# A change to a kernel

A Trainium2 kernel in Tile. Each change is traced through the code before it is run; then its result is given, and at the end why.

## The inputs

From the reference program:

~~~python
D_MODEL = 1024
BATCH = 1
SEQ = 128
DEPTH = 1
DEC_BATCH = 1
DEC_SEQ = 1024
PAST_LEN = 128
GRID_W = 64
GLA_HEADS = 4
GLA_DK = D_MODEL // 16
GLA_DV = D_MODEL // 8
GLA_LOWRANK = 16
GLA_GATE_NORM = 16.0
HGRN_HEADS = 4
HGRN_EXPAND = D_MODEL // 8
HGRN_DV = D_MODEL // 8
GLA_KW = GLA_HEADS * GLA_DK
GLA_VW = GLA_HEADS * GLA_DV
HGRN_KW = HGRN_HEADS * HGRN_EXPAND
HGRN_VW = HGRN_HEADS * HGRN_DV
IN_SIZES = (GLA_KW, GLA_KW, GLA_VW, GLA_VW, 2 * GLA_LOWRANK, HGRN_KW, 2 * HGRN_KW, HGRN_VW, HGRN_VW)
IN_WIDTH = GLA_KW * 2 + GLA_VW * 2 + 2 * GLA_LOWRANK + HGRN_KW * 3 + HGRN_VW * 2
FFN_HIDDEN = ((8 * D_MODEL // 3 + 127) // 128) * 128
CONV_W = 3
CHUNK = 16
EPS = 1e-6
kernel_name = 'hybrid_gla_hgrn2_diffusion_step'
_drawn_inputs = setup_inputs
def setup_inputs(seed: int = 0) -> dict:
    key = jax.random.key(seed)
    ks = jax.random.split(key, 24)
    n = lambda i, shape: jax.random.normal(ks[i], shape, jnp.float32)
    return {
        'x_prompt': n(0, (BATCH, SEQ, D_MODEL)),
        'x_sample': n(1, (DEC_BATCH, DEC_SEQ, D_MODEL)),
        'state_gla': 0.5 * n(2, (DEC_BATCH, DEPTH, 2, GLA_HEADS, GLA_DK, GLA_DV)),
        'state_hgrn': 0.5 * n(3, (DEC_BATCH, DEPTH, 2, HGRN_HEADS, HGRN_EXPAND, HGRN_DV)),
        'c': n(4, (DEC_BATCH, D_MODEL)),
        'c_ctx': n(5, (D_MODEL,)),
        'w_ada': 0.5 * D_MODEL ** -0.5 * n(6, (DEPTH, D_MODEL, 6 * D_MODEL)),
        'b_ada': 0.02 * n(7, (DEPTH, 6 * D_MODEL)),
        'norm1': 1.0 + 0.02 * n(8, (DEPTH, D_MODEL)),
        'norm2': 1.0 + 0.02 * n(9, (DEPTH, D_MODEL)),
        'w_in': D_MODEL ** -0.5 * n(10, (DEPTH, D_MODEL, IN_WIDTH)),
        'w_gla_up': GLA_LOWRANK ** -0.5 * n(11, (DEPTH, 2, GLA_LOWRANK, GLA_KW)),
        'b_gla': 0.1 * n(12, (DEPTH, 2, GLA_KW)),
        'hgrn_lb': 0.5 * n(13, (DEPTH + 1, 2, HGRN_KW)),
        'gla_norm': 1.0 + 0.02 * n(14, (DEPTH, GLA_DV)),
        'hgrn_norm': 1.0 + 0.02 * n(15, (DEPTH, HGRN_DV)),
        'w_out': D_MODEL ** -0.5 * n(16, (DEPTH, D_MODEL, D_MODEL)),
        'w_ffn_up': D_MODEL ** -0.5 * n(17, (DEPTH, D_MODEL, 2 * FFN_HIDDEN)),
        'ffn_conv': (CONV_W * CONV_W) ** -0.5 * n(18, (DEPTH, CONV_W, CONV_W, 2 * FFN_HIDDEN)),
        'b_ffn_conv': 0.02 * n(19, (DEPTH, 2 * FFN_HIDDEN)),
        'w_ffn_down': FFN_HIDDEN ** -0.5 * n(20, (DEPTH, FFN_HIDDEN, D_MODEL)),
        'final_norm': 1.0 + 0.02 * n(21, (D_MODEL,)),
    }
def setup_inputs(seed=0):
    import zlib
    import numpy as np
    out = dict(_drawn_inputs(seed))
    spreads = {}
    factors = {'state_gla': 8.0,
     'state_hgrn': 7.513,
     'norm2': 8.0,
     'gla_norm': 8.0,
     'hgrn_norm': 8.0,
     'b_ffn_conv': 8.0,
     'final_norm': 2.749}
    for name, (base, spread) in spreads.items():
        noise = np.random.default_rng([zlib.crc32(name.encode()), seed]).standard_normal(out[name].shape)
        drawn = base * np.exp(spread * noise) if base else spread * noise
        out[name] = __import__('jax').numpy.asarray(drawn.astype(out[name].dtype))
    for name, factor in factors.items():
        out[name] = (out[name] * factor).astype(out[name].dtype)
    return out
~~~

## The kernel

This version passes the check below. Parts that the changes do not touch are left out, as marked.

~~~python
from contextlib import ExitStack, nullcontext
from itertools import chain
import concourse.bass as bass
import concourse.tile as tile
from concourse import mybir
from concourse._compat import with_exitstack
F32 = mybir.dt.float32
F32R = mybir.dt.float32r
BF16 = mybir.dt.bfloat16
U8 = mybir.dt.uint8
AF = mybir.ActivationFunctionType
ALU = mybir.AluOpType
PSUM = bass.MemoryType.PSUM
DRAM = bass.MemoryType.DRAM
P = 128
D = 1024
NS = 1024
NT = 1152
NTILE = 9
KT = 8
BL = 384
NHID = 22
NPAIR = 11
# ... lines 24 to 29 stand in the diff
EPS = 1e-6
def aps(t, off, dims, p0=0, p1=P):
    b = t[p0:p1, off : off + 1]
    return bass.AP(b.tensor, b.offset, [list(b.ap[0])] + [list(d) for d in dims])
def flat(t):
    n = len(t.shape)
    if n == 2:
        return t
    names = " ".join("abcdef"[: n - 1])
    return t.rearrange(f"p {names} -> p ({names})")
@with_exitstack
def kernel_body(ctx: ExitStack, tc: tile.TileContext, ins, outs, stop=None):
    nc = tc.nc
    y_prompt, y_sample, new_gla, new_hgrn = outs
    def pool(stack, name, bufs, space=None, side=None):
        kw = {} if space is None else {"space": space}
        if side is not None:
            kw["side"] = side
        return stack.enter_context(tc.tile_pool(name=name, bufs=bufs, reuse_waits="tile", **kw))
    mm = nc.tensor.matmul
    anchor = {}
    def after(key):
        return tc.issue_after(anchor[key].ins) if key in anchor else nullcontext()
# ... lines 53 to 61 left out
    low_masks = mixc.tile([P, NLOW, LB], U8, name="low_masks")
# ... lines 63 to 67 left out
    scr_merged = [[dram.tile([P, 2, 2, BL], F32, name=f"scr_m{p}_{b}") for b in range(3)] for p in range(4)]
# ... lines 69 to 79 left out
    slots = {"w": [wpa], "raw": [rawp], "n": 0, "fixed": None, "raws": [], "hold": False, "held": []}
# ... lines 81 to 83 left out
    def next_raw():
        slots["raws"].append(slots["raws"].pop(0))
        return slots["raws"][-1]
    def load_w(srcs, shape, eng):
        if slots["fixed"]:
            raw = next_raw()
            hi, lo = slots["fixed"].pop(0)
            slots["fixed"].append((hi, lo))
        else:
            wp = turn("w")
            raw = turn("raw").tile([P] + shape, F32, name="raw", tag="raw")
            hi = wp["h"].tile([P] + shape, F32R, name="wh", tag="wh")
            lo = wp["l"].tile([P] + shape, F32R, name="wl", tag="wl")
        if isinstance(srcs, (list, tuple)):
            n = shape[-1] // len(srcs)
            for i, src in enumerate(srcs):
                anchor["load"] = nc.sync.dma_start(raw[..., i * n : (i + 1) * n], src)
        else:
            anchor["load"] = nc.sync.dma_start(raw, srcs)
        def split():
            nc.scalar.activation(hi, raw, AF.Copy)
            split_lo(eng, lo, raw, hi)
        if slots["hold"]:
            slots["held"].append(split)
# ... lines 108 to 141 left out
    def seq_cols(c):
        seq.append((1, lambda: w_cols(w_in, c, nc.gpsimd)))
    def seq_wide(c):
        seq.append((2, lambda: w_wide(w_in, [c], nc.gpsimd)))
    stored = set()
    def seq_w_out(*fs):
        for f in fs:
            stored.add(len(seq))
            seq.append((1, lambda f=f: split_w_out(f)))
# ... lines 151 to 177 left out
    seq.append((1, held_cols))
    n_in = len(seq)
    for f in (0, 1, 2, 7):
        seq.append((1, lambda f=f: reload_w_out(f)))
    seq.append((1, lambda: reload_w_out(0)))
# ... lines 183 to 198 left out
    def seq_product(p):
        for j in range(NPAIR):
            seq.append((1, lambda j=j: load_pair(p, j)))
    for p in (1, 2, 6):
        seq_product(p)
    seq.append((0, lambda: split_prompt()))
    for f in range(NHID):
        seq.append((1, lambda f=f: w_rows(w_down, f, nc.vector)))
# ... lines 207 to 209 left out
    def prefetch_w(limit=99):
        slots = 0
        k = pos["used"]
        while k < pos["end"] and slots + seq[k][0] <= min(limit, pos["slots"]):
            slots += seq[k][0]
            if k >= pos["issued"]:
                pos["got"].append(seq[k][1]())
# ... lines 217 to 222 left out
            prefetch_w()
        pos["used"] += 1
        return pos["got"][pos["used"] - 1]
    def next_ws(n):
        prefetch_w()
        pos["used"] += n
        return pos["got"][pos["used"] - n : pos["used"]]
    es_ps1 = ExitStack()
    ps_mm = pool(es_ps1, "ps_mm", 2, PSUM)
    ps_lv = pool(es_ps1, "ps_lv", 2, PSUM)
    ps_x = pool(es_ps1, "ps_x", 1, PSUM)
    ps_o = pool(es_ps1, "ps_o", 2, PSUM)
    ps_a = pool(es_ps1, "ps_a", 1, PSUM)
# ... lines 236 to 242 stand in the diff
    xp = pool(es0, "x", 3)
    tp = pool(es0, "t", 7)
    crow = rowp.tile([16, P], F32, name="crow")
    nc.sync.dma_start(crow[0:8, :], ins["c_ctx"].rearrange("(k p) -> k p", p=P))
    nc.sync.dma_start(crow[8:16, :], ins["c"].rearrange("o (k p) -> (o k) p", p=P))
    nc.sync.dma_start(ident, ins["ident"])
    modr = {}
    def load_bias(gi, g):
        nc.vector.memset(modr[g], 0.0)
        t = modr[g][:, :]
        pitch = list(t.ap[0])[0]
        for v in range(2):
            dst = bass.AP(t.tensor, t.offset + v * pitch, [[32 * pitch, 4], [1, 512]])
# ... lines 256 to 264 left out
    def ada_mm(ps, piece, kt, js):
        for i, j in enumerate(js):
            mm(
                ps[32 * j : 32 * j + 32, :],
# ... lines 269 to 275 left out
    def ada_finish(g, ps):
        nc.vector.tensor_tensor(modr[g], ps, modr[g], op=ALU.add)
# ... lines 278 to 304 left out
    def rstd_of(sq_pool, x, tag, junk=None):
        if junk is None:
# ... lines 307 to 310 left out
        anchor["pow"] = nc.gpsimd.tensor_tensor(st[:, 1:2], st[:, 0:1], mhalf[:, 0:1], op=ALU.pow)
# ... lines 312 to 326 left out
    for i in range(2):
        ps = (ps_a, ps_mm)[i].tile([2 * 32, 512], F32, name="ada", tag=("ada", "mm")[i])
        psA.append(ps)
        for kt in range(KT):
# ... lines 331 to 334 left out
            for j in range(2):
                mm(
                    ps[32 * j : 32 * j + 32, :],
# ... lines 338 to 390 left out
    def modulate(g, xns, s, b, hi, lo, psum, tpool, lo_eng, each=None, t_act=(), kts=range(KT)):
        for kt in kts:
# ... lines 393 to 397 left out
            parts = [(0, BL, 1)] if g < 2 else [(0, 2 * P, 1), (2 * P, BL, 0)]
            for c0, c1, v in parts:
                if kt in t_act:
                    nc.scalar.activation(
                        t[:, c0:c1], pt[:, c0:c1], AF.Identity, scale=s(kt, v), bias=b(kt, v)
                    )
                    continue
# ... lines 405 to 408 left out
            for (c0, c1, hp_), (_, _, lp_) in zip(h_, l_):
                nc.scalar.activation(hp_, t[:, c0:c1], AF.Copy)
                split_lo(lo_eng[kt % len(lo_eng)], lp_, t[:, c0:c1], hp_)
            if each is not None:
                each(kt, t)
    h1h = [[hp.tile([P, BL], F32R, name=f"h1h{k}", tag="h") for _ in range(3)] for k in range(KT)]
    h1l = [[hp.tile([P, BL], F32R, name=f"h1l{k}", tag="h") for _ in range(3)] for k in range(KT)]
    def proj_d(w, b):
        hi, lo = w
        ps = ps_mm.tile([P, BL], F32, name="mm", tag="mm")
        n = 0
        for kt in range(KT):
            for a, h in ((hi, h1h), (hi, h1l), (lo, h1h)):
                mm(ps, a[:, kt, :], h[kt][b], start=(n == 0), stop=(n == 23))
                n += 1
        return ps
    def new_pj(nm):
        return pjp.tile([P, BL], F32, name=nm, tag="pj")
    def evac(ps, nm, scale=1.0):
        t = new_pj(nm)
        nc.scalar.activation(t, ps, AF.Copy, scale=scale)
        return t
    first_q, first_k = {}, {}
    for g in (2, 1, 0):
# ... lines 433 to 436 left out
        plr = ps_mm.tile([P, BL], F32, name="mm", tag="mm")
        parts_lr = []
        def lr_part(kt, t):
            parts_lr.append((kt, t))
# ... lines 441 to 443 left out
            while parts_lr:
                kt, t = parts_lr.pop()
                j = kt % 4
                with tc.issue_after(last.ins) if last is not None else nullcontext():
                    last = mm(
# ... lines 449 to 455 left out
        for i in range(2):
            if g == 2 and i == 1:
                ada_first(1)
            modulate(
# ... lines 460 to 465 left out
                ((ps_o, "o"), (ps_lv, "lv")),
# ... lines 467 to 473 left out
        nc.scalar.activation(lrs, plr, AF.Copy)
# ... lines 475 to 483 left out
            first_k[1] = evac(proj_d(wk, 1), "kj")
            first_q[0] = evac(proj_d(wq, 0), "qj", 0.125)
            first_k[0] = evac(proj_d(wk, 0), "kj")
    mraw = wap_.tile([P, 7, P], F32, name="mraw", tag="wa")
    nc.sync.dma_start(mraw, ins["masks"])
    nc.vector.tensor_copy(masks, mraw)
    for j in range(0, P, LB):
        nc.vector.tensor_copy(low_masks[j : j + LB], mraw[j : j + LB, 0:NLOW, j : j + LB])
    es0.close()
    s2 = const.tile([P, KT, 2], F32, name="s2")
    b2 = const.tile([P, KT, 2], F32, name="b2")
    gate1, conv_c, last_head, w_late, again = {}, [], [], {}, {}
    vp = pool(es1, "v", 4)
# ... lines 497 to 504 stand in the diff
    sm = pool(es1, "small", 4)
    BN = [slice(b * BL, (b + 1) * BL) for b in range(3)]
    ORDER = (2, 1, 0)
    T_ORDER = (6, 7, 8, 3, 4, 5, 0, 1, 2)
    def proj_d_steps(w, b, done):
        hi, lo = w
        ps = ps_mm.tile([P, BL], F32, name="mm", tag="mm")
        n = 0
        for kt in range(KT):
            for a, h in ((hi, h1h), (hi, h1l), (lo, h1h)):
                anchor["fill"] = mm(ps, a[:, kt, :], h[kt][b], start=(n == 0), stop=(n == 23))
                n += 1
            if kt == KT - 1:
                done(ps)
            yield 3 * BL
    def proj_t_steps(w, t, done):
        ps = ps_mm.tile([P, 2 * P], F32, name="mm", tag="mm")
        ts_ = slice(t % 3 * P, (t % 3 + 1) * P)
        n = 0
        for kt in range(KT):
            hi, lo = w[kt // 4]
            for h, a in ((h1h, hi), (h1h, lo), (h1l, hi)):
                anchor["fill"] = mm(
                    ps, h[kt][t // 3][:, ts_], a[:, kt % 4, :], start=(n == 0), stop=(n == 23)
                )
                n += 1
            if kt == KT - 1:
                done(ps)
            yield 3 * 2 * P
    def cols_steps(into, nm, scale=1.0):
        w = next_w()
        for b in ORDER:
            def done(ps, b=b):
                into[b] = evac(ps, nm, scale)
            yield from proj_d_steps(w, b, done)
    def v_steps(into):
        w = next_w()
        vs = [vp.tile([P, NTILE, P], F32, name="v", tag="v") for _ in range(2)]
        into.extend(vs)
        for t in T_ORDER:
            def done(ps, t=t):
                for i in range(2):
                    nc.scalar.activation(vs[i][:, t, :], ps[:, i * P : (i + 1) * P], AF.Copy)
            yield from proj_t_steps(w, t, done)
    def g_steps(into, norm_col):
        w = next_w()
        for b in range(3):
            def done(ps, b=b):
                g = new_pj("g")
                with after("exp"):
                    anchor["sigmoid"] = nc.scalar.activation(g, ps, AF.Sigmoid)
                nc.vector.scalar_tensor_tensor(
                    g, ps, vcol[:, norm_col : norm_col + 1], g, op0=ALU.mult, op1=ALU.mult
                )
                into[b] = g
            yield from proj_d_steps(w, b, done)
    D_COLS, V_COLS = 9 * KT * BL, 3 * NTILE * KT * 2 * P
# ... lines 562 to 564 left out
    for n in range(6):
        u = Group()
        u.gla = n < 2
        u.hd = n - 2
        u.tau = n
        u.heads = [(0, 64), (64, P)] if u.gla else [(0, P)]
        u.q, u.k, u.f, u.bb = {}, {}, {}, {}
        u.v, u.g = [], [{} for _ in u.heads]
        u.tot, u.res, u.stf, u.stb = {}, {}, {}, {}
        groups.append(u)
# ... lines 575 to 578 left out
    def fill_steps():
        early = []
        for f in range(2):
            early.append(qp.tile([P, 2, BL], F32R, name="me", tag="Q"))
# ... lines 583 to 586 left out
        conv_c.append(late.tile([P, 396], F32, name="convc"))
# ... lines 588 to 613 left out
        with tc.issue_after(held.ins):
            ws[2] = next_w()
        nc.sync.dma_start(wos[4].bitcast(F32), scr_wo[4])
        ms.append(load_merged(0, 3))
        ws.update({f: (t[:, 0, :], t[:, 1, :]) for f, t in wos.items()})
# ... lines 619 to 628 left out
        for b in range(2):
            if b == 1:
                ms = [load_merged(b, p) for p in range(4)]
            for i in range(3):
                t = 3 * b + i
                xs = flat(vp.tile([P, NTILE, P], F32, name="v", tag="v"))
# ... lines 635 to 637 left out
                for half, f in FIRST if t == 0 else [(half, f) for half in range(2) for f in range(7)]:
                    cs = slice(half * 512, (half + 1) * 512)
                    if f == 0:
                        pss[half] = ps_mm.tile([P, 512], F32, name="mm", tag="mm")
                    ps = pss[half]
                    for n, (a, wi) in enumerate(((0, 0), (0, 1), (1, 0))):
                        lhs = early[f][:, a, ts_] if b == 0 and f < 2 else ms[f // 2][:, f % 2, a, ts_]
                        anchor["fill"] = mm(ps, lhs, ws[f][wi][:, cs], start=(f + n == 0), stop=(f == 6 and n == 2))
                    if f == 6:
                        e = evp.tile([P, 512], F32, name="ev", tag="ev")
                        nc.vector.tensor_tensor(e, ps, gate[:, cs], op=ALU.mult)
                        nc.vector.tensor_tensor(e, e, xs[:, cs], op=ALU.add)
                        nc.gpsimd.dma_start(scr_pre[t][:, cs], e)
                    yield 3 * 512
                if t == 0:
                    cv = ins["ffn_conv"].rearrange("o a b (k p) -> (o a b k) p", p=P)
                    cr = flat(vp.tile([P, NTILE, P], F32, name="v", tag="v"))
# ... lines 655 to 662 left out
                if t == 4:
                    pos["end"] = n_in + 4
                    w_late.update({f: ws[f] for f in range(1, 7)})
# ... lines 666 to 668 left out
    parts = [(v_steps, (groups[0].v,), V_COLS)]
    pairs = {}
    def part_cols(into, nm, scale=1.0):
        parts.append((cols_steps, (into, nm, scale), D_COLS))
    def part_v(into):
        parts.append((v_steps, (into,), V_COLS))
    def part_g(n):
        u = groups[n]
        for i in range(len(u.heads)):
            parts.append((g_steps, (u.g[i], col["gla_norm" if u.gla else "hgrn_norm"]), D_COLS))
# ... lines 679 to 691 left out
    parts.append((fill_steps, (), FILL_COLS))
    def all_steps():
        for fn, args, _ in parts:
            yield from fn(*args)
    GOALS = [0] + [c * D_COLS for c in (5.5, 11.5, 18.1, 23.7, 28.6)] + [30 * D_COLS + FILL_COLS - REST_COLS]
    wupp = pool(es1, "wup", 1)
    def start_group(u):
        if u.gla:
# ... lines 700 to 708 left out
        for d, st, c in ((0, u.stf, 0), (1, u.stb, 7)):
            st[c] = stp.tile([P, P], F32, name="st", tag="st")
            nc.sync.dma_start(st[c], src[d])
    def gates(u, b):
        fb = fbp.tile([P, 2, BL], F32, name="fb", tag="fb")
        k = kp.tile([P, 2, BL], F32, name="k", tag="k")
        if u.gla:
# ... lines 716 to 718 left out
            for d in range(2):
                ps = ps_o.tile([P, BL], F32, name="o", tag="o")
                mm(ps, u.wup[:, d, :], lrs, start=True, stop=True)
                bc = vcol[:, col["b_gla"] + 2 * d + u.tau : col["b_gla"] + 2 * d + u.tau + 1]
                first = nc.scalar.activation(k[:, d, :], ps, AF.Abs, bias=bc)
                pss.append(ps)
                bcs.append(bc)
            with tc.issue_after(first.ins), after("sigmoid"):
                ld = nc.scalar.preload_act_table_set("natural_log_exp_and_others")
            with tc.issue_after(ld.ins):
                for d in range(2):
                    a = k[:, d, :]
                    f = fb[:, 1 - d, :]
                    nc.scalar.activation(a, a, AF.Exp, scale=-1.0)
# ... lines 733 to 735 left out
                    anchor["exp"] = nc.scalar.activation(f, f, AF.Exp, scale=1.0 / 16.0)
            nc.scalar.activation(k[:, 0, :], u.k[b], AF.Copy)
            nc.vector.tensor_copy(k[:, 1, :], u.k[b])
            return fb, k, u.k[b]
        for i, src in ((1, u.f[b]), (0, u.bb[b])):
# ... lines 741 to 743 left out
            with after("exp"):
                nc.scalar.activation(fb[:, i, :], src, AF.Sigmoid)
                nc.scalar.activation(k[:, dd, :], src, AF.Sigmoid, scale=-1.0)
            nc.vector.tensor_scalar(fb[:, i, :], fb[:, i, :], oc, lc, op0=ALU.mult, op1=ALU.add)
            nc.vector.tensor_scalar(k[:, dd, :], k[:, dd, :], oc, None, op0=ALU.mult)
        k0 = flat(sp.tile([P, 3, P], F32, name="k0", tag="S"))
        nc.gpsimd.tensor_tensor(k0, k[:, 0, :], k[:, 1, :], op=ALU.add)
        return fb, k, k0
    def levels(u, b, fb, k, k0):
        q = u.q[b]
        Q = qp.tile([P, 2, BL], F32, name="Q", tag="Q")
        Qf_, kf_, ff_ = flat(Q), flat(k), flat(fb)
        nc.vector.tensor_tensor(Q, fb, q.unsqueeze(1).to_broadcast([P, 2, BL]), op=ALU.mult)
        S = [sp.tile([P, 3, P], F32, name="S", tag="S") for _ in u.heads]
        SL = [S_[:, :, 0:LB] for S_ in S]
        u.res[b] = (S, Q)
        def halves(lev):
            return 1 << lev, BL >> (lev + 1)
        def mixed(src, lev):
            h, NB = halves(lev)
            t = mp.tile([P, BL], F32, name="m15", tag="m15")
            nc.scalar.activation(
                aps(t, 0, [[2 * h, NB], [h, 2], [1, h]]), aps(src, 0, [[2 * h, NB], [BL + h, 2], [1, h]]), AF.Copy
            )
            return t
        def update(lev):
            h, NB = halves(lev)
            mix = [[BL + h, 2], [2 * h, NB], [1, h]]
            qm = aps(Qf_, 0, mix)
            nc.vector.tensor_tensor(qm, qm, aps(ff_, 2 * h - 1, [[BL - h, 2], [2 * h, NB], [0, h]]), op=ALU.mult)
            km = aps(kf_, 0, mix)
            nc.vector.tensor_tensor(
                km, km, aps(ff_, BL + 2 * h - 1, [[-(BL + h), 2], [2 * h, NB], [0, h]]), op=ALU.mult
            )
            t2 = aps(ff_, 2 * h - 1, [[BL, 2], [2 * h, NB]])
            nc.vector.tensor_tensor(t2, t2, aps(ff_, h - 1, [[BL, 2], [2 * h, NB]]), op=ALU.mult)
        def queries(lev, src, i, j, r0, r1):
            c = i * P + j * LB
            if lev < NLOW:
                h = 1 << max(lev, 0)
                if src is not Q:
                    return src[r0:r1, c : c + LB]
                return aps(Qf_, c, [[2 * h, LB // (2 * h)], [BL + h, 2], [1, h]], r0, r1)
            w = LB << (lev - NLOW)
            o = 1 - j * LB // w % 2
            c = i * P + j * LB // (2 * w) * 2 * w + o * w
            return (src[r0:r1, o] if src is Q else src[r0:r1])[:, c : c + w]
        def burst(*parts):
            widths = [LB << max(lev - NLOW, 0) for lev, _, _ in parts]
            pss = [ps_lv.tile([P, 3 * sum(widths)], F32, name="lv", tag="lv") for _ in u.heads]
            strips, at = [], 0
            for w in widths:
                strips.append([ps[:, at : at + 3 * w].rearrange("p (i n) -> p i n", i=3) for ps in pss])
                at += 3 * w
            last = anchor.get("paced")
            with tc.high_priority(offset=BURST_AHEAD):
                for (lev, keys, src), got in zip(parts[::-1], strips[::-1]):
                    for i in range(3):
                        for j in range(P // LB):
                            js = slice(j * LB, (j + 1) * LB)
                            for ps, (r0, r1) in zip(got, u.heads):
                                with tc.issue_after(last.ins) if last is not None else nullcontext():
                                    last = mm(
                                        ps[js, i, :],
                                        keys[r0:r1, i * P + j * LB : i * P + (j + 1) * LB],
                                        queries(lev, src, i, j, r0, r1),
                                        start=True,
                                        stop=True,
                                        skip_group_check=True,
                                    )
            return strips, last
        def keep(lev, strip):
            for S_, SL_, ps in zip(S, SL, strip):
                if lev < NLOW:
                    nc.vector.copy_predicated(SL_, low_masks[:, lev : lev + 1, :].to_broadcast([P, 3, LB]), ps)
                    continue
                w = LB << (lev - NLOW)
                n = P // w
                nc.vector.copy_predicated(
                    S_.rearrange("p i (j n) -> p i j n", j=n),
# ... lines 824 to 854 stand in the diff
        for i in (2, 1, 0):
            c = 3 * b + i
            need = [d for d in range(2) if not (d == 0 and c == 7) and not (d == 1 and c == 0)]
            yield "keys", 0
            pku = ps_x.tile([P, 4, P], F32, name="x", tag="x")
            pk, pu = pku[:, 0:2, :], pku[:, 2:4, :]
            for d in need:
                nc.tensor.transpose(pk[:, d, :], k[:, d, i * P : (i + 1) * P], ident)
            kts = ktp.tile([P, 2, P], F32, name="kt", tag="kt")
            d0, d1 = need[0], need[-1] + 1
            nc.scalar.activation(kts[:, d0:d1, :], pk[:, d0:d1, :], AF.Copy)
            yield "product", 0
            for d in need:
                for v, (r0, r1) in zip(u.v, u.heads):
                    anchor["mm"] = mm(pu[r0:r1, d, :], kts[:, d, r0:r1], v[:, c, :], start=True, stop=True, skip_group_check=True)
            if c == 8:
                for d in range(2):
                    o = stp.tile([P, P], F32, name="st", tag="st")
                    nc.scalar.activation(o, pu[:, d, :], AF.Copy)
                    nc.gpsimd.dma_start(u.new(d), o)
            else:
                if 0 in need:
                    u.stf[c + 1] = stp.tile([P, P], F32, name="st", tag="st")
                    nc.scalar.activation(u.stf[c + 1], pu[:, 0, :], AF.Copy)
                if 1 in need:
                    u.stb[c - 1] = stp.tile([P, P], F32, name="st", tag="st")
# ... lines 881 to 893 left out
    def out_first(u, i, b):
        r0, r1 = u.heads[i]
        S, Q = u.res[b][0][i], u.res[b][1]
        po = ps_o.tile([P, 3, P], F32, name="o", tag="o")
        for j in range(3):
# ... lines 899 to 901 left out
            anchor["mm"] = mm(o, S[:, j, :], u.v[i][:, c, :], start=True, stop=(c == 8))
            if c < 8:
                mm(o, Q[r0:r1, 1, cs], u.stf[c][r0:r1, :], start=False, stop=False)
                anchor["mm"] = mm(o, Q[r0:r1, 0, cs], u.stb[c][r0:r1, :], start=False, stop=True)
        return out_norm(u, po)
    def out_norm(u, po):
        on = (pjp if u is groups[5] else op_).tile([P, 3, P], F32, name="on", tag="pj" if u is groups[5] else "on")
# ... lines 909 to 913 left out
        for j in range(3):
            nc.scalar.activation(on[:, j, :], po[:, j, :], AF.Copy, scale=ss[:, 1, j : j + 1])
        return on
    def out_inter(u, b):
        Q = u.res[b][1]
        pos_ = [ps_o.tile([P, 3, P], F32, name="o", tag="o") for _ in u.heads]
        for j in range(2 if b == 2 else 3):
            c = 3 * b + j
            for d, st in ((1, u.stf[c]), (0, u.stb[c])):
                for po, (r0, r1) in zip(pos_, u.heads):
                    anchor["mm"] = mm(
                        po[:, j, :],
                        Q[r0:r1, d, j * P : (j + 1) * P],
# ... lines 927 to 932 left out
    def out_scores(u, b, pos_):
        for S_, v, po in zip(u.res[b][0], u.v, pos_):
            for j in range(3):
                anchor["mm"] = mm(
                    po[:, j, :], S_[:, j, :], v[:, 3 * b + j, :], start=False, stop=(j == 2), skip_group_check=True
# ... lines 938 to 940 left out
    def out_second(u, i, b, on):
# ... lines 942 to 944 left out
        rs = flat(on)
        nc.vector.tensor_tensor(rs, pt, u.g[i][b], op=ALU.mult)
        if u is groups[5]:
            nc.scalar.activation(last_head[b][:, 0, :], rs, AF.Copy)
            split_lo(nc.vector, last_head[b][:, 1, :], rs, last_head[b][:, 0, :])
            return
        if u is groups[2] or u is groups[4]:
            hi = flat(vp.tile([P, NTILE, P], F32R, name="hi", tag="v"))[:, 0:BL]
# ... lines 953 to 955 left out
        nc.scalar.activation(hi, rs, AF.Copy)
        split_lo(nc.vector, lo, rs, hi)
        f = 2 * u.tau + i if u.gla else 4 + u.hd
        for j, part in enumerate((hi, lo)):
            nc.gpsimd.dma_start(scr_merged[f // 2][b][:, f % 2, j, :], part.bitcast(F32))
        merged_done.add((f, b))
    def out_steps(u):
        if u.gla:
            for b, (first, second) in enumerate(((7, 9), (10, 12), (15, 17)) if u.tau == 0 else ((9, 11), (12, 14), (15, 17))):
                yield "half", first
                pos_ = out_inter(u, b)
                yield "full", first
                ons = out_scores(u, b, pos_)
                for i, on in enumerate(ons):
                    yield "full", second
                    out_second(u, i, b, on)
            return
        before = None
        for b in range(3):
            yield "full", 3 + b
            on = out_first(u, 0, b)
            if before is not None:
                yield "full", 4 + b
                out_second(*before)
            before = (u, 0, b, on)
        yield "full", 7
        out_second(*before)
    class Steps:
        def __init__(self, it):
            self.it = it
            self.next = next(it, None)
        def step(self, kind, slot=99):
            if self.next is None or self.next[0] != kind or self.next[1] > slot:
                return False
            self.next = next(self.it, None)
            return True
        def drain(self):
            while self.next is not None:
                self.step(self.next[0])
# ... lines 995 to 997 left out
    def ada_load(spare=False):
        if ada_todo:
            g, kt, half = ada_todo.pop(0)
            if spare:
                piece = flat(vp.tile([P, NTILE, P], F32, name="v", tag="v"))[:, 0:1024]
                piece = piece.rearrange("p (j n) -> p j n", j=4)
            else:
                piece = rawp.tile([P, 4, 256], F32, name="raw", tag="raw")
# ... lines 1006 to 1008 left out
            ada_open.append((g, kt, half, piece))
    def ada_product():
# ... lines 1011 to 1015 left out
        for j in range(4):
            mm(
# ... lines 1018 to 1024 left out
        if kt == KT - 1 and half == 1:
            modr[g] = rawp.tile([P, 512], F32, name="modr", tag="raw")
            load_bias("ABC".index(g), g)
            nc.vector.tensor_tensor(modr[g], ada_ps[g], modr[g], op=ALU.add)
            nc.gpsimd.dma_start(scr_mod[g], modr[g])
    def drain(it):
        for _ in it:
            pass
    steps, streamed = all_steps(), 0
    def stream(goal, after):
        nonlocal streamed
        while streamed < goal:
            with tc.issue_after(after.ins) if after is not None else nullcontext():
                got = next(steps, None)
# ... lines 1039 to 1046 stand in the diff
        if n == 0:
            start_group(u)
            ready = gates(u, 2)
        if n == 5:
            anchor.pop("paced")
        for bi, b in enumerate(ORDER):
            fb, k, k0 = ready
# ... lines 1054 to 1066 stand in the diff
                    if b > 0:
                        ready = gates(u, b - 1)
                    else:
# ... lines 1070 to 1076 stand in the diff
                                while slots["held"]:
                                    slots["held"].pop(0)()
                        outs_.step("full", at)
                        if part == 1:
# ... lines 1081 to 1087 stand in the diff
            states = Steps(state_steps(u, b, k))
        outs_.drain()
        outs_ = Steps(out_steps(u))
    tail = 0
    for it in (states, outs_):
        while it.next is not None:
            it.step(it.next[0])
            tail += 1
            stream(GOALS[6] + REST_COLS * tail / 13, anchor["mm"])
    drain(steps)
    while ada_todo or ada_open:
        ada_load()
        ada_product()
    ran = {}
    def run(eng, fn):
        if ran.get("free"):
            return fn()
        with tc.issue_after(ran[eng].ins) if eng in ran else nullcontext():
            ran[eng] = fn()
    UP0 = ("11", "12", "21", "22", "s1", "s2", "s4", "s3")
    def prepare_up():
# ... lines 1109 to 1119 left out
        def split(nm, place, keep):
            hi = fbp.tile([P, 512], F32R, name="up_hi", tag="fb")
            lo = fbp.tile([P, 512], F32R, name="up_lo", tag="fb") if keep else r[place].bitcast(F32R)
            run("act", lambda: nc.scalar.activation(hi, r[place], AF.Copy))
            run("dve", lambda: split_lo(nc.vector, lo, r[place], hi))
# ... lines 1125 to 1141 left out
    es1.close()
# ... lines 1143 to 1147 left out
    pos.update(end=n_out, slots=2)
# ... lines 1149 to 1175 left out
    def gate_bc(t, js, v):
        for half, j in enumerate(js):
            pt = ps_p.tile([P, 512], F32, name="x", tag="x")
            rr = 32 * j + v
            run("pe", lambda: mm(pt, ident[:, rr : rr + 1].to_broadcast([P, P]), modr["B"], start=True, stop=True))
            run("act", lambda: nc.scalar.activation(t[:, half * 512 : (half + 1) * 512], pt, AF.Copy))
    def scaled(kt, v, dst, src):
        if kt % 2:
            run("act", lambda: nc.scalar.activation(
                dst, src, AF.Identity, scale=s2[:, kt, v : v + 1], bias=b2[:, kt, v : v + 1]
# ... lines 1186 to 1197 left out
    def half_hi(nm, n, raw):
        run("act", lambda: nc.scalar.activation(HB["h"][nm][:, :, pieces[n]], raw, AF.Copy))
# ... lines 1200 to 1235 left out
    def norm(t):
        if t > 4:
            new_xn(t)
        run("act", lambda: nc.scalar.activation(xns[t], xts[t], AF.Copy, scale=sts[t][:, 1:2]))
# ... lines 1240 to 1273 left out
    def modulate_prompt(kt):
        run("act", lambda: nc.scalar.activation(
            again["p"][:, kt, :], turned["p", kt // 4][:, kt % 4, :], AF.Identity, scale=s2[:, kt, 0:1], bias=b2[:, kt, 0:1]
        ))
    def head7(t):
        us[t] = ps_u.tile([P, D], F32, name="u", tag="u")
        ts_ = slice(t % 3 * P, (t % 3 + 1) * P)
        def fn():
            for n, (a, wi) in enumerate(((0, 0), (0, 1), (1, 0))):
                for cs in (slice(0, 512), slice(512, D)):
                    last = mm(
# ... lines 1285 to 1289 left out
    def heads(t, n0, n1):
        if n0 == 0:
            us[t] = ps_u.tile([P, D], F32, name="u", tag="u")
        def product(at):
            f = HEADS[t][at]
            for n, (a, wi) in enumerate(((0, 0), (0, 1), (1, 0))):
                lhs = last_head[2][:, a, (t - 6) * P : (t - 5) * P] if f == 7 else mhs_[t][:, f, a, :]
                for cs in (slice(0, 512), slice(512, D)):
                    last = mm(
                        us[t][:, cs], lhs, w_late[f][wi][:, cs], start=(at + n == 0), stop=(at == 7 and n == 2)
                    )
            return last
        for at in range(n0, n1):
            run("pe", lambda: product(at))
# ... lines 1304 to 1390 left out
    for nm, fs in (("b22", (3, 4)), ("t2", (5, 6))):
        for x, f in zip("hl", fs):
# ... lines 1393 to 1442 left out
    accs.update({i: accp.tile([P, NT], F32, name=f"acc{i}") for i in (1, 3)})
    tmp.update({i: accs[i][:, 0:1024].rearrange("p (k n) -> p k n", k=4) for i in (1, 3)})
# ... lines 1445 to 1448 left out
    def next_slots(now, before22):
        for x in range(4):
            r2, r1 = [now["s1"], before22], [now["s4"], now["21"]]
            new = dict(zip(("21", "22"), r2 if x % 2 == 0 else r2[::-1]))
            new.update(zip(("11", "12"), r1 if x < 2 else r1[::-1]))
            if (new["21"] < new["11"]) == (new["22"] < new["12"]):
                new.update(s1=now["11"], s4=now["s2"], s2=now["12"], s3=now["s3"])
                yield new
# ... lines 1457 to 1469 left out
    SLOT = plan_slots([dict(zip(("21", "22", "11", "12", "s1", "s4", "s2", "s3"), (6, 7, 4, 0, 3, 8, 2, 5)))])
    def sorted_by_slot(c, names):
        return sorted(names, key=lambda nm: SLOT[c][nm])
    def at(c, nm):
# ... lines 1474 to 1477 left out
    def load_row(c, row):
        for half in range(2):
            c0 = c * P if row == 1 else HID + c * P
            nc.sync.dma_start(
                at(c, f"{row}{half + 1}"),
                w_up[half * 512 : (half + 1) * 512, c0 : c0 + P].rearrange("(k p) c -> p k c", p=P),
            )
    def split_parts(c, names):
# ... lines 1486 to 1489 left out
        raw = flat(t[:, first : first + len(ss)])
        dims = [[1, 512]] if len(ss) == 1 else [[(ss[1] - ss[0]) * 512, 2], [1, 512]]
        hi, lo = (aps(flat(W[k]), ss[0] * 512, dims) for k in "hl")
        if len(ss) == 2:
            raw = raw.rearrange("p (s n) -> p s n", s=2)
        return lambda: nc.scalar.activation(hi, raw, AF.Copy), lambda eng: split_lo(eng, lo, raw, hi)
# ... lines 1496 to 1499 left out
    def weight_sums(c, eng):
        r = {nm: at(c, nm) for nm in SLOT[c]}
# ... lines 1502 to 1505 left out
    def up_product(dst, c, a, b, start, stop, kts=range(4)):
        n = 3 * kts[0]
        for kt in kts:
            for x, y in (("h", "h"), ("h", "l"), ("l", "h")):
                last = mm(
# ... lines 1511 to 1525 left out
    def load_first(nm, dst=None):
        for i, x in enumerate("hl"):
            to = dst[x] if dst else W[x][:, SLOT[0][nm]]
            nc.sync.dma_start(flat(to).bitcast(F32), scr_up[i][:, UP0.index(nm)])
# ... lines 1530 to 1547 left out
    def prompt_work():
# ... lines 1549 to 1551 left out
        run("act", lambda: nc.scalar.activation(HB["h"]["p"], again["p"], AF.Copy))
# ... lines 1553 to 1559 left out
    def second_sum(to, a, b, op, eng):
        return eng.tensor_tensor(at(1, to), at(1, a), at(1, b), op=op)
# ... lines 1562 to 1573 left out
    def first_sums():
        F, S = u[0]
# ... lines 1576 to 1578 left out
        run("dve", lambda: tt(S[:, 512:NS], S[:, 0:512], copies["p5"], op=ALU.add))
# ... lines 1580 to 1589 left out
    def conv_tiles(c):
# ... lines 1591 to 1596 left out
        used.append(ab)
# ... lines 1598 to 1612 left out
    def sum_copy(i, src):
        sums_todo.append(lambda: nc.gpsimd.dma_start(sums[i], src))
    def sum_add(i, src):
        for q in range(0, P, 32):
            qs = slice(q, q + 32)
            sums_todo.append(lambda qs=qs: nc.gpsimd.dma_start(sums[i][qs], src[qs], accum_op=ALU.add))
# ... lines 1619 to 1626 left out
    def conv_rows(u, ch, acc, ra=0, rb=NROW):
        wc = lambda t: convc[:, t * 44 + ch : t * 44 + ch + 1]
        bc = vcol[:, col["conv_b"] + ch : col["conv_b"] + ch + 1]
        anchor["rows"] = nc.scalar.activation(
            acc[:, ra * GRID : rb * GRID], u[:, ra * GRID : rb * GRID], AF.Identity, bias=bc, scale=wc(4)
# ... lines 1632 to 1634 left out
        for dy in (-1, 0, 1):
            for dx in (-1, 0, 1):
                if dy == 0 and dx == 0:
                    continue
# ... lines 1639 to 1650 left out
    def conv_prompt(pp, ch, acc):
        wc = lambda t: convc[:, t * 44 + ch : t * 44 + ch + 1]
        bc = vcol[:, col["conv_b"] + ch : col["conv_b"] + ch + 1]
        nc.scalar.activation(acc[:, NS:NT], pp, AF.Identity, bias=bc, scale=wc(4))
# ... lines 1655 to 1663 left out
    def copy(c, nm, src):
        fn = lambda: nc.scalar.activation(copies[nm], src, AF.Copy)
        if c == 0:
            return run("act", fn)
        anchor["copy"] = fn()
# ... lines 1669 to 1690 left out
    def up_prompt(c, half):
        pk = pks[c]
        a, b = sorted(SLOT[c][f"{row}{half + 1}"] for row in (1, 2))
        def products():
            for kt in range(4):
                for n, (h, x) in enumerate((("h", "h"), ("h", "l"), ("l", "h"))):
                    last = mm(
                        pk,
                        HB[h]["p"][:, 4 * half + kt, :],
                        aps(flat(W[x]), a * 512 + kt * P, [[(b - a) * 512, 2], [1, P]]),
# ... lines 1701 to 1706 left out
    def prompt_columns(c):
# ... lines 1708 to 1714 left out
        with after("conv") if c < 2 else nullcontext():
            conv_prompt(pp[:, 1 if up_first else 0, :], c, acc[c][0])
            conv_prompt(pp[:, 0 if up_first else 1, :], 22 + c, acc[c][1])
    def second_conv(c):
        with tc.issue_after(anchor["conv"].ins):
            conv_rows(u[c][1], 22 + c, acc[c][1])
    def second_gate(c):
        accg, accu = acc[c]
        with after("p1") if c == 0 else nullcontext():
            nc.scalar.activation(accg, accg, AF.Silu)
        gs[c] = accg
        last = nc.gpsimd.tensor_tensor(accg, accg, accu, op=ALU.mult)
        nc.gpsimd.dma_start(scr_g[c], accg)
        if sums_todo and c > 0:
            with tc.issue_after(last.ins):
# ... lines 1730 to 1737 left out
    for c in range(NHID + 1):
# ... lines 1739 to 1742 left out
        if c == 0:
            u[0].append(ps_u.tile([P, NS], F32, name="u", tag="u"))
# ... lines 1745 to 1778 left out
        if c > 0:
            if last_c:
                up(c, 3, range(2))
            u[c].append(ps_u.tile([P, NS], F32, name="u", tag="u"))
            up(c, 1)
            if c == 1:
                anchor["p1"] = anchor["copy"]
# ... lines 1786 to 1800 left out
        if c and n:
            with tc.issue_after(anchor["p1"].ins) if c == 1 else nullcontext():
# ... lines 1803 to 1806 left out
        F, S = u[c]
# ... lines 1808 to 1819 left out
        copy_pt = lambda: nc.scalar.activation(pt_t, pks[c], AF.Copy)
        if c == 0:
            run("act", copy_pt)
            with tc.issue_after(ran["act"].ins), tc.issue_after(ran["dve"].ins):
                anchor["conv"] = conv_rows(F, c, acc[c][0])
            ran["act"] = anchor["rows"]
        else:
            copy_pt()
        if c > 0 and n:
            with tc.issue_after(anchor["copy"].ins) if c == 1 else nullcontext():
                split_slots(n, ("s2", "s4"), nc.gpsimd)
        if c == 1:
            with tc.issue_after(anchor["copy"].ins):
                split_slots(n, ("21", "22"), nc.gpsimd)
            load_row(n + 1, 2)
        if c > 0:
            if not last_c:
                up(c, 7)
            nc.vector.tensor_tensor(S[:, 512:NS], S[:, 0:512], copies["p5"], op=ALU.add)
        if c > 0:
            anchor["conv"] = conv_rows(F, c, acc[c][0])
# ... lines 1841 to 1853 left out
    slots["fixed"] = [tuple(flat(W[k][:, a : a + 2]) for k in "hl") for a, _ in last_pairs(SLOT)]
    slots["fixed"] += [tuple(wpc.tile([P, D], F32R, name=f"w{k}{i}") for k in "hl") for i in range(3)]
    slots["raws"] = [flat(t[:, 2 * i : 2 * i + 2]) for t in (ra, sr) for i in range(2)]
    slots["raws"] += [wpc.tile([P, D], F32, name=f"raw{i}") for i in range(2)]
    pos.update(end=len(seq), slots=6)
# ... lines 1859 to 1866 left out
    def load_gates():
        for v in (1, 0):
            gate2[v] = gpp.tile([P, D], F32, name=f"gate2_{v}")
            for half in range(2):
                rr = 32 * (2 + half) + v
                with tc.issue_after(anchor["load"].ins):
# ... lines 1873 to 1876 left out
    def split_prompt():
        for c0 in range(0, NHID, 8):
# ... lines 1879 to 1883 left out
            nc.scalar.activation(g_ph[:, cs], raw, AF.Copy)
            split_lo(nc.vector, g_pl[:, cs], raw, g_ph[:, cs])
    def load_y(t):
        ys[t] = yp.tile([P, D], F32, name=f"y{t}", tag=f"y{4 if t == 8 else t}")
        with tc.issue_after(anchor["load"].ins):
# ... lines 1889 to 1897 left out
    def square(t, half, cs=None, to=None):
        fs = cs or HF[half]
        to = half if to is None else to
        junk = ep.tile([P, 512], BF16, name="junk2", tag="junk2")[:, 0 : fs.stop - fs.start]
        nc.scalar.activation(junk, ys[t][:, fs], AF.Square, accum_out=sq[t][:, to : to + 1])
    def finish_root(t, first, parts=None):
        q = sq[t]
        nc.vector.tensor_scalar(q[:, 2:3], q[:, first : first + 1], 1.0 / D, EPS, op0=ALU.mult, op1=ALU.add)
        for i in parts or (1 - first,):
            nc.vector.scalar_tensor_tensor(q[:, 2:3], q[:, i : i + 1], 1.0 / D, q[:, 2:3], op0=ALU.mult, op1=ALU.add)
        nc.gpsimd.tensor_tensor(q[:, 3:4], q[:, 2:3], mhalf[:, 0:1], op=ALU.pow)
        nc.scalar.activation(ys[t][:, HF[first]], ys[t][:, HF[first]], AF.Copy, scale=q[:, 3:4])
    def finish_rest(t, first):
        y, q, last = ys[t], sq[t], 1 - first
# ... lines 1912 to 1920 left out
    def load_norm():
        with tc.issue_after(anchor["load"].ins):
            nc.sync.dma_start(fn, ins["final_norm"].rearrange("(o d) -> o d", o=1).to_broadcast([P, D]))
    def product(banks, start, stop, done, tail=0, head=0, beside={}, last=None):
        for js in ([tuple(range(head))] if head else []) + [(j,) for j in range(head, NPAIR - tail)] + ([tuple(range(NPAIR - tail, NPAIR))] if tail else []):
            ws = [next_w() for _ in js] if len(js) == 1 else next_ws(len(js))
            if js[0] in beside:
                beside[js[0]]()
            for i in range(4):
                ts_ = slice(i * P, (i + 1) * P)
                cols = pieces if last and i == 3 and js[-1] == NPAIR - 1 else (slice(0, 512),)
                for cs in cols:
                    for j, w in zip(js, ws):
                        for n, (a, b) in enumerate(((0, 0), (0, 1), (1, 0))):
                            with tc.issue_after(anchor["down"].ins) if j < head else nullcontext():
                                anchor["down"] = mm(
# ... lines 1937 to 1947 left out
    def copy_bank(into, nm):
        def done(i):
            into[i] = cp.tile([P, 512], F32, name=nm, tag=nm)
            nc.scalar.activation(into[i], xb[i], AF.Copy)
        return done
    def bank(pool_, nm):
        return [p.tile([P, 512], F32, name=nm, tag=nm) for p in pool_ for _ in range(2)]
    xb = bank(ps_b, "xb")
    anchor["down"] = ran["pe"]
# ... lines 1957 to 1973 left out
    for c in range(NHID):
# ... lines 1975 to 1977 left out
        for n, (a, w) in enumerate(((g_ph, hi), (g_ph, lo), (g_pl, hi))):
            for half in range(2):
                mm(yb[half], a[:, c, :], w[:, HF[half]], start=(c == 0 and n == 0), stop=(c == NHID - 1 and n == 2))
# ... lines 1981 to 2001 left out
    def last_piece(i, cs):
# ... lines 2003 to 2005 left out
        if cs.start:
            with tc.issue_after(added.ins):
                finish_rest(i - 1, 0)
            finish_root(i, 0, parts=(1, 4))
# ... lines 2010 to 2022 left out
def _constants():
# ... lines 2024 to 2027 left out
    for lev in range(7):
        m[:, lev, :] = (x >> lev) == 1
# ... lines 2030 to 2036 left out
def build(nc, shapes, outs_kind="ExternalOutput", stop=None):
    ins = {
        n: nc.dram_tensor(f"in_{n}_dram", s, dt, kind="ExternalInput").ap() for n, (s, dt) in shapes.items()
    }
    outs = [
        nc.dram_tensor(f"out_{i}_dram", s, F32, kind="ExternalOutput").ap() for i, (s, _) in enumerate(_OUTS)
# ... lines 2043 to 2045 left out
def kernel(**inputs):
# ... lines 2047 to 2051 left out
    arrays.update(_constants())
# ... lines 2053 to 2056 left out
~~~

## The check

Each version is built for the chip and then run in the instruction-level simulator with its race detector on. The run must end, and the outputs must be finite and agree with the reference within bounds. A version can fail by a data race, a semaphore race, a deadlock, NaN or inf, wrong values, a read of memory that it has not written, or a refusal by the build. The simulator fills memory that was never written with NaN and refuses most reads of bytes that still belong to an earlier tile. Tile gives a tile its slot at its first write; tiles of one tag take their slots in the order in which the code first writes them, while other ready work may be reordered; a deadlock over slots is found when the kernel is built. The race detector takes semaphore waits and drains, with what follows from them, as order. Queue order serves between TensorE's matmuls and transposes, except in the row-tile case below; on another engine it does not order a compute instruction's write after an earlier compute instruction's read, whatever the distance. It also counts as data races, when nothing orders them, two engines on one PSUM bank and 32-partition quadrant, reads included; two matmuls from different row tiles of one tiling mode into one bank and quadrant; and two Pool instructions in which different Q7 cores both read or both write the same 16 partitions, the cores being counted from each operand's start partition. A wait on an engine's compute instruction covers its earlier compute instructions. Most reads of SBUF or PSUM bytes last written under another tensor's name are refused, padding included.

## Change 1, to the kernel above

~~~diff
--- before.py
+++ after.py
@@ -24,6 +24,7 @@
 HID = 2816
 GRID = 64
 BURST_AHEAD = 1000
+BURSTS = {True: (2, 4, 6), False: (2, 6)}
 NLOW = 5
 LB = 32
 NROW = 16
@@ -236,7 +237,7 @@
     es_h = ExitStack()
     hp = pool(es_h, "h1", 48, side="right")
     es1 = ExitStack()
-    pjp = pool(es1, "pj", 13)
+    pjp = pool(es1, "pj", 10)
     es0 = ExitStack()
     rowp = pool(es0, "rows", 1)
     wap_ = pool(es0, "wa", 12)
@@ -497,8 +498,8 @@
     fbp = pool(es1, "fb", 2)
     kp = pool(es1, "k", 2)
     ktp = pool(es1, "kt", 2)
-    mp = pool(es1, "m15", 3)
-    stp = pool(es1, "stt", 23)
+    mp = pool(es1, "m15", 7)
+    stp = pool(es1, "stt", 20)
     qp = pool(es1, "q", 5)
     sp = pool(es1, "s", 8)
     op_ = pool(es1, "on", 3)
@@ -824,31 +825,35 @@
                     masks[:, lev : lev + 1, :].rearrange("p o (j n) -> p o j n", j=n).to_broadcast([P, 3, n, w]),
                     ps.unsqueeze(2).to_broadcast([P, 3, n, w]),
                 )
-        k_0 = mixed(kf_, 0)
-        (diag, s0), last = burst((-1, k0, q), (0, k_0, Q))
-        for SL_, ps in zip(SL, diag):
-            nc.scalar.activation(SL_, ps, AF.Copy, scale=2.0 if u.gla else 1.0)
-        keep(0, s0)
-        update(0)
-        yield last
-        for lev in (1, 3, 5):
-            ka, qa = mixed(kf_, lev), mixed(Qf_, lev)
-            update(lev)
-            kb = mixed(kf_, lev + 1)
-            yield last
-            strips, last = burst((lev, ka, qa), (lev + 1, kb, Q))
-            for n in range(2):
-                keep(lev + n, strips[n])
-            update(lev + 1)
-            if lev == 3:
-                for S_, SL_ in zip(S, SL):
-                    for j in range(LB, P, LB):
-                        nc.scalar.activation(S_[j : j + LB, :, j : j + LB], SL_[j : j + LB], AF.Copy)
-            if lev == 5:
+        def place():
+            for S_, SL_ in zip(S, SL):
+                for j in range(LB, P, LB):
+                    nc.scalar.activation(S_[j : j + LB, :, j : j + LB], SL_[j : j + LB], AF.Copy)
+        last = None
+        parts = [(-1, k0, q)]
+        for lev in range(7):
+            if lev in BURSTS[u.gla]:
+                parts.append((lev, mixed(kf_, lev), Q))
+                strips, last = burst(*parts)
+                for (at, _, _), strip in zip(parts, strips):
+                    if at < 0:
+                        for SL_, ps in zip(SL, strip):
+                            nc.scalar.activation(SL_, ps, AF.Copy, scale=2.0 if u.gla else 1.0)
+                        continue
+                    if at == NLOW:
+                        place()
+                    keep(at, strip)
+                parts = []
+                update(lev)
+            else:
+                parts.append((lev, mixed(kf_, lev), mixed(Qf_, lev)))
+                update(lev)
+            if lev == 6:
                 tl = sm.tile([P, 2, 3], F32, name="tl", tag="tl")
                 nc.vector.tensor_copy(tl, aps(ff_, P - 1, [[BL, 2], [P, 3]]))
                 u.tot[b] = tl
             yield last
+            last = None
         yield last
     def state_steps(u, b, k):
         tl = u.tot[b]
@@ -1039,8 +1044,10 @@
             if got is None:
                 return
             streamed += got
+    def behind(last):
+        return tc.issue_after(last.ins) if last is not None else nullcontext()
     none = Steps(iter(()))
-    states, outs_, ready = none, none, None
+    states, outs_, ready, last = none, none, None, None
     for n, u in enumerate(groups):
         if not u.gla:
             u.v = [u.vpair[u.hd % 2]]
@@ -1054,13 +1061,13 @@
             lv = levels(u, b, fb, k, k0)
             for slot in range(8):
                 at = 8 * bi + slot
-                last = anchor["mm"] = next(lv)
+                last = anchor["mm"] = next(lv) or last
                 if (2, 0, 6) <= (n, bi, slot) < (5, 0, 0) and slot % 2 == 0:
-                    with tc.issue_after(last.ins):
+                    with behind(last):
                         with tc.high_priority(offset=BURST_AHEAD):
                             ada_product()
                         ada_load(spare=(n, bi) >= (2, 2))
-                with tc.issue_after(last.ins):
+                with behind(last):
                     outs_.step("half", at)
                     states.step("product")
                 if slot == 5 and (b > 0 or n < 5):
@@ -1070,7 +1077,7 @@
                         start_group(groups[n + 1])
                         ready = gates(groups[n + 1], 2)
                 for part in range(2):
-                    with tc.issue_after(last.ins):
+                    with behind(last):
                         if part == 0:
                             states.step("keys")
                             if n == 5:
@@ -1081,7 +1088,7 @@
                             outs_.step("full", at)
                     goal = GOALS[n] + (GOALS[n + 1] - GOALS[n]) * (16 * bi + 2 * slot + part + 1) / 48
                     stream(goal, None if n == bi == 0 else anchor["mm"] if n == 5 else last)
-                    if n < 5 and slot % 2 == 0 and part == 1:
+                    if n < 5 and slot + 2 in BURSTS[u.gla] and part == 1:
                         anchor["paced"] = anchor["fill"]
             drain(lv)
             states.drain()
~~~

### Trace

1. Hunks in order.
 - `BURSTS` is a new constant: GLA groups burst after levels 2, 4, 6; HGRN groups after 2, 6.
 - `pj` goes from 13 to 10 buffers (BL fp32 each).
 - `m15` goes from 3 to 7 and `stt` from 23 to 20.
 - `levels` is rewritten: parts collect until a burst level, so more strips share one `ps_lv` tile, and the block copy becomes `place()`.
 - `behind(last)` tolerates None, and `next(lv) or last` keeps the older burst.
 - `anchor["paced"]` is set only when `slot + 2` is a burst level.

2. SBUF space. `pj` frees 3 × 1536 = 4608 B and `stt` frees 3 × 512 = 1536 B. `m15` adds 4 × 1536 = 6144 B. The change is 0 B per partition, in the same `es1` stack.

3. PSUM width. Does a combined burst still fit a bank? Widths are `LB << max(lev - NLOW, 0)`: 32 up to level 5, 64 at level 6.
 - First burst (-1, 0, 1, 2): 3 × 128 = 384 fp32.
 - GLA (3, 4): 192. GLA (5, 6): 288.
 - HGRN (3, 4, 5, 6): 3 × 160 = 480.
 The Trainium skill's PSUM page gives 512 fp32 per bank, so each tile stays within one.

4. Flags and row tiles. Each strip is written once with `start=True, stop=True`, so clearing a bank's bits can lose no partial sum; the skill says that data is kept when bits are cleared. GLA's heads use rows 0:64 and 64:128, different row tiles, but `pss` holds one tile per head, hence separate banks. The 32-partition outputs `ps[js]` are column tiles. ACT reads the diagonal strip and DVE reads the others from the same bank: `keep(0)` writes `SL` after the ACT copy wrote it, which gives a data dependency, and Tile also serializes same-bank pairs of two engines.

5. Values, level by level. Is a key or query read after an update has changed it? At level 0, `parts.append((lev, mixed(kf_, lev), mixed(Qf_, lev)))` takes both copies before `update(0)`. `mixed` puts element 2n+s from offset 2n+(BL+1)s, exactly what the direct `queries` pattern reads. Level 1 copies after `update(0)`. Level 2 copies keys and reads `Q` directly; its update follows the burst. Part -1 uses `k0` and raw `q`, which updates never write. HGRN level 5 uses the mixed form `(src[r0:r1])[:, c:c+w]`, already the form for that level. Levels 4 and 6 are direct in GLA; in HGRN level 4 is mixed and takes the low-level slice. All agree.

6. `place()` timing. `SL` is columns 0:32 of S, shared by levels -1 to 4; `place` must follow `keep(4)` and precede `keep(5)`. With parts (5, 6) it runs at `at == NLOW`, after an earlier burst kept 3 and 4. With (3, 4, 5, 6) it runs between `keep(4)` and `keep(5)`. Levels 5 and 6 then fill the off-diagonal blocks. No unwritten block arises.

7. Generator count. There is one yield per level, 7, and a final one, 8, matching `range(8)`. The first two yields of the first block give None, so `last` and `anchor["mm"]` are None there. `behind` handles None; `stream` passes None while `n == bi == 0`; slot 2 supplies a matmul. No printed line takes `anchor["mm"].ins` earlier. `tl` is read after `update(6)`, before the last yields. This stands.

8. `m15` slots. The first burst holds 2+2+1 = 5. HGRN's second holds 2+2+2+1 = 7, all written before its matmuls. Seven are needed and seven exist; earlier ones are released by the previous burst, which needs none of these. GLA's later bursts hold 3.

9. `stt` with 20. A group keeps `stf[0..7]` and `stb[0..7]`: 16. The next group's `start_group` loads 2, and chunk 8 writes 2 outputs: 20. Does chunk 7 then need a 21st? For group 1, `out_inter` of group 0 block 0 runs at slot 7 and releases six; chunk 7's product comes about slot 10. For group 2 the first release is slot 9, taken by `outs_.step("half", at)` before the `product` step there. HGRN groups have used all of their states by slot 7. So 20 suffices.

10. `pj` with 10: could a fill's evacuation wait for a tile whose reader waits for that fill? The order of parts in 679–691 is left out; the GOALS fit q, f, bb of the next group being finished about when its loop starts, with g of the old group produced afterwards.
 - Group 0: six first tiles, `v` first (no pj), then q and k of group 1 as blocks 2 and 1 retire.
 - Group 1: the fifth g waits for q[2], k[2], now read until slot 2's burst. Of the fills, the last that this burst waits for is `paced`, the fill matmul of slot 0, which can run on in the second `ps_mm` buffer. No cycle.
 - Group 2: after gates of block 1 release f and bb, q[1], q[0], f[0], bb[0] plus six g make 10.
 - Group 3: nine new tiles and q[0] make 10 until slot 18.
 - Group 5's `on` tiles come when q, f and bb are mostly gone.
 The count meets 10 repeatedly; an excess mostly delays an evacuation, since gates depend on f and bb already written.

11. `S` and `Q` slots. HGRN's `k0` (tag S) is now read until slot 2 rather than 0, but the next `k0` is written at slot 5. At group 2: six old S, `k0`, one S make 8; `k0` goes before the next. S of block 1 is written at slot 10, after `out_scores` from slot 9. `Q` is written at the start of each block as before.

12. Pacing. HGRN sets `paced` at slots 0 and 4, GLA at 0, 2, 4, before bursts two slots later. `anchor["fill"]` exists after slot 0's first stream, whose goal is above 0. At n = 5 the pop finds a key set in group 4. `last` at slots 0 and 1 is the previous block's burst, earlier in program order, so edges point forward.

13. Weighing. Arithmetic, bank width and total space close exactly. The riskiest place is the first write of new `pj` tiles with 10 slots while q and k live until slot 2's burst; it closes on the printed lines by `anchor["paced"] = anchor["fill"]` naming an earlier fill, with two `ps_mm` buffers of slack. The unseen order of parts leaves some chance of a slot deadlock. The forecast is a pass.

Verdict before the run: it passes the check (chance of passing: 77 in 100).

### Result

The version passed the check.

## Why change 1 passed

A near version deadlocked:

~~~text
DeadlockException: Deadlock detected!
Tile k_4563 (needed by I-4565, InstActivation from kernel.py::746) is waiting for a slot of tag 'k' (without tag= or offset=, a tile's tag is its name) of pool 'k' (bufs=2); all of that tag's slots are held by k_3523, k_4088.
Tile m15_4358 (needed by I-4359, InstActivation from kernel.py::765) is waiting for a slot of tag 'S' of pool 's' (bufs=11); all of that tag's slots are held by S_2518, S_2519, S_3096, S_3097, S_3710, S_3711, k0_4097, m15_4260, m15_4262, m15_4305, m15_4307.
[cut]
~~~

From that version to this one:

~~~diff
--- before.py
+++ after.py
@@ -238,5 +238,5 @@
     hp = pool(es_h, "h1", 48, side="right")
     es1 = ExitStack()
-    pjp = pool(es1, "pj", 13)
+    pjp = pool(es1, "pj", 10)
     es0 = ExitStack()
     rowp = pool(es0, "rows", 1)
@@ -499,7 +499,8 @@
     kp = pool(es1, "k", 2)
     ktp = pool(es1, "kt", 2)
-    stp = pool(es1, "stt", 23)
+    mp = pool(es1, "m15", 7)
+    stp = pool(es1, "stt", 20)
     qp = pool(es1, "q", 5)
-    sp = pool(es1, "s", 11)
+    sp = pool(es1, "s", 8)
     op_ = pool(es1, "on", 3)
     sm = pool(es1, "small", 4)
@@ -762,5 +763,5 @@
         def mixed(src, lev):
             h, NB = halves(lev)
-            t = flat(sp.tile([P, 3, P], F32, name="m15", tag="S"))
+            t = mp.tile([P, BL], F32, name="m15", tag="m15")
             nc.scalar.activation(
                 aps(t, 0, [[2 * h, NB], [h, 2], [1, h]]), aps(src, 0, [[2 * h, NB], [BL + h, 2], [1, h]]), AF.Copy
~~~

The place nearest to breaking is the scratch for mixed keys and queries. Five `mixed` tiles must now be live together before the first burst: two each for levels 0 and 1, one for level 2. The line that keeps it right is `t = mp.tile([P, BL], F32, name="m15", tag="m15")`, with `mp = pool(es1, "m15", 7)`.

The near version drew these from tag `S` with 11 slots. Its message lists the 11 holders: six `S` tiles, `k0_4097` and four `m15`; a fifth, `m15_4358`, waits. The `S` tiles are likely group 1's (three blocks, two heads), and the block is likely group 2's first: 6 + 1 + 5 = 12. `k0_4097` is read by the burst that needs the fifth tile. In the code the first `S` pair goes only at `yield "full", first` with first = 9, and the steps there run under `behind(last)`, which keeps their matmuls after that burst, which stands at slot 2. The `k` wait in the message is likely a consequence.

Here `S` holds 6 + 1, and 8 once the block's own `S` is written: exactly `sp = pool(es1, "s", 8)`. Tag `m15` peaks at 2 + 2 + 2 + 1 = 7 in the HGRN burst after level 6, exactly its 7 slots. That first writes within a tag follow code order is the rule stated in the check; that the tiles of one tag share its slots shows in the message's list of holders. The deadlock is a build finding, so the near version gave no program.

The trace in hindsight. Steps 8 and 11 decided it: five and seven `m15` tiles against 7 slots, and "six old S, `k0`, one S make 8" against 8. Both recount correctly, as do the widths 384, 192, 288 and 480 and the 20 states of step 9. Step 13, however, put the chief risk on `pj`. The near version kept `pj` at 13, so its run does not test that; what it shows is that the scratch and the `S` tiles do not fit together in one tag of 11 slots. Step 10 rests on the left-out order of the parts and on "an excess mostly delays an evacuation", a guess; the result settles that 10 slots build without deadlock, not the counts given group by group. Step 9's release of states also leans on left-out lines of `state_steps`; the pass settles 20 slots. No chip run is shown.

To carry over. When a burst is made to collect more parts before its first matmul, count every scratch tile live at that matmul, tag by tag, together with the older tiles of that tag whose readers come later in the code.
